# A change to a kernel

A Trainium2 kernel in raw Bass. Each change is traced through the code before it is run; then its result is given, and at the end why.

## The inputs

From the reference program:

~~~python
D_MODEL = 1024
BATCH = 1
SEQ = 512
DEPTH = 1
HEAD_DIM = 64
N_HEADS_SB = 8
N_HEADS_FOX = 8
D_SB = N_HEADS_SB * HEAD_DIM
D_FOX = N_HEADS_FOX * HEAD_DIM
D_FF = 2816
CONV_WIDTH = 3
Q_BLOCK = 128
LN_EPS = 1e-5
DEEPNORM_ALPHA = (2.0 * DEPTH) ** 0.25
DEEPNORM_BETA = (8.0 * DEPTH) ** -0.25
FORGET_BIAS_MEAN = 3.0
SPLIT_SIZES = (D_SB, D_SB, D_SB, D_FOX, D_FOX, D_FOX, N_HEADS_FOX, D_MODEL, D_MODEL)
SPLIT_POINTS = tuple(int(v) for v in np.cumsum(SPLIT_SIZES)[:-1])
N_IN = int(sum(SPLIT_SIZES))
kernel_name = 'hybrid_stickbreak_fox_convglu_deepnorm'
_drawn_inputs = setup_inputs
def setup_inputs(seed: int = 0) -> dict:
    key = jax.random.key(seed)
    ks = jax.random.split(key, 16)
    f32 = jnp.float32
    x = jax.random.normal(ks[0], (BATCH, SEQ, D_MODEL), f32)
    col_scale = np.ones((N_IN,), np.float32)
    bounds = (0,) + SPLIT_POINTS + (N_IN,)
    for idx in (2, 5):
        col_scale[bounds[idx]:bounds[idx + 1]] = DEEPNORM_BETA
    bias_offset = np.zeros((N_IN,), np.float32)
    bias_offset[bounds[6]:bounds[7]] = FORGET_BIAS_MEAN
    w_in = jax.random.normal(ks[1], (DEPTH, D_MODEL, N_IN), f32) * D_MODEL ** -0.5 * jnp.asarray(col_scale)
    b_in = 0.02 * jax.random.normal(ks[2], (DEPTH, N_IN), f32) + jnp.asarray(bias_offset)
    w_proj_sb = jax.random.normal(ks[3], (DEPTH, D_SB, D_MODEL), f32) * D_SB ** -0.5 * DEEPNORM_BETA
    w_proj_fox = jax.random.normal(ks[4], (DEPTH, D_FOX, D_MODEL), f32) * D_FOX ** -0.5 * DEEPNORM_BETA
    w_out = jax.random.normal(ks[5], (DEPTH, D_MODEL, D_MODEL), f32) * D_MODEL ** -0.5 * DEEPNORM_BETA
    ln1_g = 1.0 + 0.02 * jax.random.normal(ks[6], (DEPTH, D_MODEL), f32)
    ln1_b = 0.02 * jax.random.normal(ks[7], (DEPTH, D_MODEL), f32)
    w_up = jax.random.normal(ks[8], (DEPTH, D_MODEL, 2 * D_FF), f32) * D_MODEL ** -0.5
    w_conv = jax.random.normal(ks[9], (DEPTH, CONV_WIDTH, D_FF), f32) * CONV_WIDTH ** -0.5
    b_conv = 0.02 * jax.random.normal(ks[10], (DEPTH, D_FF), f32)
    w_down = jax.random.normal(ks[11], (DEPTH, D_FF, D_MODEL), f32) * D_FF ** -0.5 * DEEPNORM_BETA
    ln2_g = 1.0 + 0.02 * jax.random.normal(ks[12], (DEPTH, D_MODEL), f32)
    ln2_b = 0.02 * jax.random.normal(ks[13], (DEPTH, D_MODEL), f32)
    return {'x': x, 'w_in': w_in, 'b_in': b_in, 'w_proj_sb': w_proj_sb,
            'w_proj_fox': w_proj_fox, 'w_out': w_out, 'ln1_g': ln1_g, 'ln1_b': ln1_b,
            'w_up': w_up, 'w_conv': w_conv, 'b_conv': b_conv, 'w_down': w_down,
            'ln2_g': ln2_g, 'ln2_b': ln2_b}
def setup_inputs(seed=0):
    import zlib
    import numpy as np
    out = dict(_drawn_inputs(seed))
    spreads = {}
    factors = {'ln1_b': 2.741, 'b_conv': 8.0, 'ln2_g': 2.892, 'ln2_b': 2.747}
    for name, (base, spread) in spreads.items():
        noise = np.random.default_rng([zlib.crc32(name.encode()), seed]).standard_normal(out[name].shape)
        drawn = base * np.exp(spread * noise) if base else spread * noise
        out[name] = __import__('jax').numpy.asarray(drawn.astype(out[name].dtype))
    for name, factor in factors.items():
        out[name] = (out[name] * factor).astype(out[name].dtype)
    return out
~~~

## The kernel

This version passes the check below. Parts that the changes do not touch are left out, as marked.

~~~python
import concourse.bass as bass
from concourse import mybir
from contextlib import ExitStack
P = 128
D_MODEL = 1024
SEQ = 512
HEAD_DIM = 64
D_SB = 512
D_FOX = 512
N_FORGET = 8
D_FF = 2816
CONV_WIDTH = 3
LN_EPS = 1e-5
ALPHA = 2.0 ** 0.25
KB = D_MODEL // P
SB = SEQ // P
FB = D_FF // P
# ... lines 18 to 37 left out
FILLS = fills_of_halves()
# ... lines 39 to 49 left out
        last = fill_banks[-1][-1]
# ... lines 51 to 54 left out
FILL_BANKS, MIXED_BANKS = banks_of_halves()
QK_BLOCK = {(h // 2 + 1, index): FIRST[h] + k for h in range(HALVES) for k, (kind, index) in enumerate(FILLS[h])
            if kind == "qk"}
N_MERGE = FIRST[HALVES]
N_UP = N_MERGE + KB
N_DOWN = N_UP + 2 * FB
# ... lines 61 to 66 stand in the diff
COL_CW = COL_F + 1
COL_CB = COL_CW + CONV_WIDTH * FB
COL_SEL = COL_CB + FB
COL_MASK = COL_SEL + 6
N_COLS = COL_MASK + N_FORGET
KEY_OFF = [0, 640, 1024, 512]
QUERY_OFF = [896, 1024, 512, 0]
FLAT = 1280
MASKED = ([(768, 2)], [(384, 1), (1152, 1)])
def layer(nc, xT, x_tok, w_stream, w_out, cols, rows, square, out):
    f32, f32r, bf16 = mybir.dt.float32, mybir.dt.float32r, mybir.dt.bfloat16
    ACT, ALU, AX = mybir.ActivationFunctionType, mybir.AluOpType, mybir.AxisListType
    ds = bass.ds
    K = 1024
    area_w = (nc.sbuf_base + 63) // 64 * 64
    area_x, area_o, area_g = area_w + 32 * K, area_w + 64 * K, area_w + 96 * K
    area_a, area_c = area_w + 128 * K, area_w + 198 * K
    assert area_c + 5952 + 4 * K <= nc.sbuf_usable_end
    def at(name, shape, dt, offset):
        return nc.alloc_sbuf_tensor_at(name, shape, dt, offset=offset)
    w_raw = at("w_raw", [P, W_SLOTS, 1024], f32, area_w)
    w_lo = at("w_lo", [P, W_SLOTS, 1024], f32r, area_w)
    w_hi = at("w_hi", [P, W_SLOTS, 1024], f32r, area_w + 16 * K)
# ... lines 90 to 100 left out
    x1T_hi = at("x1T_hi", [P, KB, SEQ], f32r, area_o)
    x1T_lo = at("x1T_lo", [P, KB, SEQ], f32r, area_o + 16 * K)
# ... lines 103 to 132 left out
    o_sum = [at("sb_o_sum", [P, SEQ], f32, area_a + 64 * K), at("fx_o_sum", [P, SEQ], f32, area_a + 56 * K)]
    fx_p = at("fx_p", [P, FLAT], f32, area_a + 54 * K)
    fx_hi = at("fx_hi", [P, FLAT], f32r, area_a + 54 * K)
    fx_lo = at("fx_lo", [P, FLAT], f32r, area_a + 59 * K)
    vb_row = at("vb_row", [P, 1024], f32, area_a + 44 * K)
    sq_raw = at("sq_raw", [P, 3, P], f32, area_a + 54 * K)
    wout_hi = at("wout_hi", [P, KB, D_MODEL], f32r, area_a)
    wout_raw = at("wout_raw", [P, KB, D_MODEL], f32, area_a + 32 * K)
    wout_lo = at("wout_lo", [P, KB, D_MODEL], f32r, area_a + 32 * K)
    mg_t = at("mg_t", [P, 2, SEQ], f32, area_a + 64 * K)
    warm = at("warm", [P, SEQ], bf16, area_a)
# ... lines 144 to 149 stand in the diff
    ident_bf = at("ident_bf", [P, P], bf16, area_c + 2624 + 1536)
    mask_bf = at("mask_bf", [P, 2, P], bf16, area_c + 2624 + 1792)
    sb_mask = at("sb_mask", [P, 2, P], f32, area_c + 2624 + 512)
    fx_mask = at("fx_mask", [P, SEQ], f32, area_g + 26 * K)
    small = area_c + 2624 + 2816
    q_bias = at("q_bias", [P, 4 * PAIRS], f32, small)
# ... lines 156 to 167 left out
    def plain(ap):
        return ap.bitcast(f32)
    with ExitStack() as ctx:
        ps = ctx.enter_context(nc.psum_tensor("ps", [P, 8 * 512], f32))
        def bank(i):
            return ps[:, 512 * i:512 * (i + 1)]
        SB_PS, FX_PS = 0, 3 * 512
        def sem(name):
            return ctx.enter_context(nc.semaphore(name))
        raw_in = [sem(f"raw_in{i}") for i in range(W_SLOTS)]
# ... lines 178 to 186 left out
        hi_ready, lo_ready = sem("hi_ready"), sem("lo_ready")
        wout_hi_done, wout_split = sem("wout_hi_done"), sem("wout_split")
        block_done = sem("block_done")
# ... lines 190 to 214 left out
        mg_a, mg_b, mg_sum, mg_hi, merged = sem("mg_a"), sem("mg_b"), sem("mg_sum"), sem("mg_hi"), sem("merged")
        out_done = sem("out_done")
        ln_added, ln_stated, ln_aggred, ln_vared = sem("ln_added"), sem("ln_stated"), sem("ln_aggred"), sem("ln_vared")
        ln_logged, ln_rooted, ln_newton, ln_halved, ln_scale = (sem("ln_logged"), sem("ln_rooted"), sem("ln_newton"),
                                                                sem("ln_halved"), sem("ln_scale"))
        ln_gained, ln_done = sem("ln_gained"), sem("ln_done")
# ... lines 221 to 230 stand in the diff
        def other_rows(e):
            return rows_of(1 - e)
        def high_of(j, e):
            r = rows_of(e)
            return (sb_q, sb_k, fx_q)[j][e][r, :] if j < 3 else k_bias_rows[r, e, :]
        def f_columns(tile, half_):
# ... lines 237 to 242 stand in the diff
        def _(sp):
            def load(n, slot):
                sp.dma_start(w_raw[:, slot, :], w_stream[ds(n, 1), :, :].rearrange("o p c -> p (o c)")
                             if not isinstance(n, int) else w_stream[n, :, :]).then_inc(raw_in[slot], 16)
            def load_x(k):
                sp.dma_start(xT_raw[:, k, :], xT[k, :, :]).then_inc(x_in[k], 16)
            sp.dma_start(xT_raw[:, 0, :], xT[0, :, :]).then_inc(x_in[0], 16)
            sp.dma_start(w_raw[:, 0, 0:512], w_stream[0, :, 0:512]).then_inc(first_in, 16)
            sp.dma_start(w_raw[:, 0, 512:1024], w_stream[0, :, 512:1024]).then_inc(raw_in[0], 16)
# ... lines 252 to 256 left out
            sp.dma_start(col[:], cols).then_inc(const_in, 16)
            sp.dma_start(ident[:], square[:, 0, :]).then_inc(const_in, 16)
            sp.dma_start(sq_raw[:], square).then_inc(const_in, 16)
            sp.dma_start(vb_row[:], rows[0, :].partition_broadcast(P)).then_inc(vb_in, 16)
            def load_row(r):
                sp.dma_start(ln_rows[:, r, :], rows[1 + r, :].partition_broadcast(P)).then_inc(row_in[r], 16)
            def load_when_free(n):
                sp.wait_ge(block_done, n - (W_SLOTS - 1))
                load(n, n % W_SLOTS)
            def stack(b):
                for e in range(2):
                    own, other = rows_of(e), other_rows(e)
                    q, k = (sb_q[e], sb_k[e]) if b == 0 else (fx_q[e], fx_k[e])
                    k_other = k_lo[own, :] if b == 0 else k_bias_rows[own, e, :]
                    sp.dma_start(plain(q[other, :]), plain(q[own, :])).then_inc(stack_in[b], 16)
                    sp.dma_start(plain(k[other, :]), plain(k_other)).then_inc(stack_in[b], 16)
            for n in range(W_SLOTS, N_PAIR + 3):
                load_when_free(n)
                if n == N_PAIR + 2:
                    sp.wait_ge(qk_split, 2)
                    stack(0)
            for h in range(HALVES):
                pair = (h + 1) // 2
                for k in range(len(FILLS[h])):
                    load_when_free(FIRST[h] + 3 + k)
                    if h % 2 == 0 and k == 0:
                        sp.wait_ge(qk_split, pair * 4 + 4)
                        stack(1)
                    if h % 2 == 1 and h < TAIL and k == 2:
                        sp.wait_ge(qk_split, pair * 4 + 2)
                        stack(0)
            load_when_free(N_MERGE + 3)
            sp.wait_ge(fx_mixed, HALVES)
            for k in range(KB):
                if k == 3:
                    sp.wait_ge(o_split[0], HALVES)
                    sp.wait_ge(o_split[1], HALVES)
                sp.dma_start(wout_raw[:, k, :], w_out[P * k:P * (k + 1), :]).then_inc(wout_in[k], 16)
                if k % 2 == 1:
                    load_when_free(N_MERGE + 4 + k // 2)
            for s in range(SB):
                load_when_free(N_UP + s)
                sp.wait_ge(merged, FREE_MERGE + 2 * s + 2)
                sp.dma_start(x1[:, s, :], x_tok[P * s:P * (s + 1), :]).then_inc(tok_in[s], 16)
# ... lines 301 to 309 stand in the diff
            for r in range(2, 4):
                load_row(r)
            sp.wait_ge(block_done, N_DOWN)
            for k in range(RESIDENT):
                sp.dma_start(r_raw[:, k, :], w_stream[N_RESIDENT + k, :, :]).then_inc(last_in[k], 16)
            n_loop = (N_RESIDENT - N_DOWN - 4) // 4
            with sp.Fori(0, n_loop) as i:
                for j in range(4):
                    sp.wait_ge(block_done, 4 * i + (N_DOWN + 1 + j))
                    load(4 * i + (N_DOWN + 4 + j), (N_DOWN + j) % 4)
            for n in range(N_DOWN + 4 + 4 * n_loop, N_RESIDENT):
                load_when_free(n)
            for s in range(SB):
                for half_ in range(2):
                    cs = slice(512 * half_, 512 * (half_ + 1))
                    sp.wait_ge(ln_done, 2 * (SB + s) + half_ + 1)
                    sp.dma_start(out[P * s:P * (s + 1), cs], x1[:, s, cs]).then_inc(stored, 16)
            sp.wait_ge(stored, 16 * 2 * SB)
        @block.gpsimd
        def _(pool):
            def low(n, slot):
                pool.wait_ge(hi_ready, n + 1)
                for half_ in range(2):
                    cs = slice(512 * half_, 512 * (half_ + 1))
                    lo = nc.gpsimd.tensor_tensor(w_lo[:, slot, cs], w_raw[:, slot, cs], plain(w_hi[:, slot, cs]),
                                                 ALU.subtract)
                lo.then_inc(lo_ready, 1)
            def v_low(pair):
                for b in range(2):
                    pool.wait_ge(v_hi_done, pair * 2 + (b + 1))
                    nc.gpsimd.tensor_tensor(v_parts[:, b, :, :, 1, :], v_of_pair(pair, b),
                                            plain(v_parts[:, b, :, :, 0, :]), ALU.subtract).then_inc(v_split, 1)
# ... lines 342 to 346 left out
            pool.wait_ge(hi_ready, N_F + 1)
            nc.gpsimd.tensor_tensor(f_columns(w_hi, 1), f_columns(w_raw, 1), plain(f_columns(w_hi, 0)),
                                    ALU.subtract).then_inc(lo_ready, 1)
# ... lines 350 to 352 left out
            for h in range(HALVES):
                for n in range(FIRST[h] + 3, FIRST[h + 1] + 3):
                    if n <= N_MERGE:
                        low(n, n % 4)
                    if h % 2 == 0 and n == FIRST[h] + 3:
                        v_low(h // 2)
            low(N_MERGE + 1, (N_MERGE + 1) % 4)
            with pool.Fori(0, 2) as i:
                for j in range(4):
                    d = 4 * i + j
                    low(4 * i + (N_MERGE + 2 + j), (N_MERGE + 2 + j) % 4)
                    pool.wait_ge(wout_hi_done, d + 1)
                    row_block = (slice(None), ds(d, 1))
                    nc.gpsimd.tensor_tensor(wout_lo[row_block].rearrange("p o c -> p (o c)"),
# ... lines 367 to 377 stand in the diff
                nc.gpsimd.tensor_tensor(r_lo[:, k, :], r_raw[:, k, :], plain(r_hi[:, k, :]),
                                        ALU.subtract).then_inc(lo_ready, 1)
        @block.scalar
        def _(act):
            def table(index):
                act.add_instruction(mybir.InstLoadActFuncSet(
                    name=nc.get_next_instruction_name(), act_func_set_id=index,
                    engine=mybir.EngineType.Activation))
            def arrived(n, slot, turn):
                act.wait_ge(raw_in[slot], turn * 16 + 16)
            def high(n, slot, turn, used):
                arrived(n, slot, turn)
                if used is not None:
                    act.wait_ge(block_done, used)
                nc.scalar.activation(w_hi[:, slot, :], w_raw[:, slot, :], ACT.Copy).then_inc(hi_ready, 1)
            def high_in_order(n):
                high(n, n % 4, n // 4, n - 3 if n >= 4 else None)
            table(SET_LN_EXP)
            for k in range(KB):
                act.wait_ge(x_in[k], 16)
                nc.scalar.activation(xT_hi[:, k, :], xT_raw[:, k, :], ACT.Copy).then_inc(xhi_ready, 1)
# ... lines 399 to 402 left out
                nc.scalar.activation(w_hi[:, 0, 512:1024], w_raw[:, 0, 512:1024], ACT.Copy).then_inc(hi_ready, 1)
            arrived(N_F, N_F % 4, N_F // 4)
            act.wait_ge(block_done, N_F - 3)
            nc.scalar.activation(f_columns(w_hi, 0), f_columns(w_raw, 0), ACT.Copy).then_inc(hi_ready, 1)
# ... lines 407 to 418 left out
            def read_qk(pair, j, bank_, done, free):
# ... lines 420 to 422 left out
                biases, scale = (q_bias, HEAD_DIM ** -0.5) if j % 2 == 0 else (col, 1.0)
                read = nc.scalar.activation(qk_t[:, j % 2, :], bank(bank_), ACT.Identity,
                                            bias=biases[:, ds(pair * 4 + j, 1)], scale=scale)
                if pair == 0:
                    for e in range(2):
                        r = rows_of(e)
                        read = nc.scalar.activation(high_of(j, e), bank(bank_)[r, :], ACT.Identity,
                                                    bias=biases[r, ds(j, 1)], scale=scale)
# ... lines 431 to 437 left out
            def read_fill(h, k):
                kind, index = FILLS[h][k]
                if kind == "gate":
                    act.wait_ge(block_done, FIRST[h] + k + 1)
                    nc.scalar.activation(g_all[:, index, :], bank(FILL_BANKS[h][k]), ACT.Identity,
                                         bias=col[:, COL_G + index:COL_G + index + 1]).then_inc(block_read, 1)
# ... lines 444 to 450 left out
            def half(h):
# ... lines 452 to 468 left out
                for r in range(SB):
                    off, width = QUERY_OFF[r], P * (r + 1)
                    nc.scalar.activation(fx_p[:, off:off + width], fx_p[:, off:off + width], ACT.Exp,
                                         bias=fx_nmax[:, r:r + 1], scale=-1.0,
# ... lines 473 to 513 left out
            for d in range(KB):
# ... lines 515 to 519 left out
                nc.scalar.activation(wout_hi[:, d, :], wout_raw[:, d, :], ACT.Copy).then_inc(wout_hi_done, 1)
# ... lines 521 to 523 left out
            def root(k):
                act.wait_ge(ln_aggred, k + 1)
                nc.scalar.activation(ln_log[:], bn_mv[:, 1:2], ACT.Ln, bias=ln_eps[:]).then_inc(ln_logged, 1)
                act.wait_ge(ln_logged, k + 1)
                nc.scalar.activation(ln_r0[:], ln_log[:], ACT.Exp, scale=-0.5).then_inc(ln_rooted, 1)
            table(SET_LN_EXP)
            def x1_high(s):
                for half_ in range(2):
                    act.wait_ge(x1_turned, 2 * s + half_ + 1)
                    nc.scalar.activation(x1T_hi[:, 4 * half_:4 * half_ + 4, P * s:P * (s + 1)],
                                         bank(2 * s + half_).rearrange("p (k c) -> p k c", c=P),
                                         ACT.Copy).then_inc(x1_hi_done, 1)
# ... lines 536 to 538 left out
                root(s)
            x1_high(SB - 1)
            table(SET_GELU)
            def a_high(f, slot):
                act.wait_ge(act_ready, f + (FREE_ACT + 1))
                if not isinstance(f, int) or W_SLOTS <= f < FB - 1:
# ... lines 545 to 569 stand in the diff
                high_in_order(N_DOWN + f + 3)
            n_loop = (N_RESIDENT - N_DOWN - 5) // 4
            with act.Fori(0, n_loop) as i:
                for j in range(4):
                    a_high(4 * i + (j + 4), j)
                    m = N_DOWN + 2 + j + 3
                    high(None, m % 4, i + m // 4, 4 * i + (m - 3))
            assert N_DOWN + 4 * n_loop + 5 == N_RESIDENT
            for k in range(RESIDENT):
                act.wait_ge(last_in[k], 16)
                nc.scalar.activation(r_hi[:, k, :], r_raw[:, k, :], ACT.Copy).then_inc(hi_ready, 1)
# ... lines 581 to 585 left out
        def _(dve):
            def split_lo(out_lo, whole, part_hi):
                return nc.vector.tensor_tensor(out_lo, whole, plain(part_hi), ALU.subtract)
            nc.vector.memset(warm[:], 0.0).then_inc(warm_set, 1)
            dve.wait_ge(first_in, 16)
            nc.vector.tensor_copy(w_hi[:, 0, 0:512], w_raw[:, 0, 0:512]).then_inc(first_hi, 1)
            for k in range(KB):
                dve.wait_ge(xhi_ready, k + 1)
                split_lo(xT_lo[:, k, :], xT_raw[:, k, :], xT_hi[:, k, :]).then_inc(xlo_ready, 1)
# ... lines 595 to 623 left out
            nc.vector.tensor_tensor(f_log[:], f_min[:], f_e[:], ALU.subtract).then_inc(f_logged, 1)
            dve.wait_ge(f_logged, 1)
            nc.vector.tensor_tensor_scan(f_cum[:], f_log[:], f_zero[:], 0.0, ALU.add, ALU.add).then_inc(f_cumed, 1)
# ... lines 627 to 629 left out
            split_lo(f_lo[:], f_cum[:], f_hi[:]).then_inc(f_lo_done, 1)
            dve.wait_ge(f_lo_done, 1)
            def forget_rows(k, c0, sides):
                nc.vector.tensor_scalar(f_tmp[:], plain(f_lo[:]), col[:, c0 + 1:c0 + 2], col[:, c0 + 2:c0 + 3],
                                        ALU.mult, ALU.add).then_inc(f_part, 1)
                dve.wait_ge(f_part, k + 1)
                for side, r in sides:
                    nc.vector.scalar_tensor_tensor(side, plain(f_hi[r, :]), col[r, c0:c0 + 1], f_tmp[r, :],
                                                   ALU.mult, ALU.add).then_inc(f_ready, 1)
            def select_bias(h, e):
                other = other_rows(e)
                nc.vector.tensor_scalar(q_bias_rows[other, e, :], f_lhs[other, :], col[other, ds(COL_MASK + h, 1)],
                                        None, ALU.mult).then_inc(sel_ready, 1)
            def split_qk(j, m, read):
                dve.wait_ge(block_read, read)
                whole = qk_t[:, j % 2, :]
                halves = [(rows_of(e), e) for e in range(2)]
                hi = [high_of(j, e) for e in range(2)]
                if m >= 4:
                    for r, e in halves:
                        last = nc.vector.tensor_copy(hi[e], whole[r, :])
                    last.then_inc(qk_hi_done, 1)
                    dve.wait_ge(qk_hi_done, m - 3)
                for r, e in halves:
                    lo = (sb_ql[e][r, :], k_lo[r, :], q_bias_rows[r, e, :], fx_k[e][r, :])[j]
# ... lines 655 to 662 stand in the diff
            select_bias(0, 0)
            for j in range(2, 4):
                split_qk(j, j, j + 1)
            def split_next(h, j):
                pair = h // 2 + 1
                if h % 2 == 0 or pair == PAIRS:
# ... lines 669 to 684 left out
            def sb_sums(h, rs=range(SB)):
                dve.wait_ge(sb_relued, h + 1)
                dve.wait_ge(sb_lned, h + 1)
                for r in rs:
                    keys = slice(QUERY_OFF[r], QUERY_OFF[r] + P * (r + 1))
                    nc.vector.tensor_tensor_scan(sb_t[:, keys][:, ::-1], sb_t[:, keys][:, ::-1], sb_r[:, keys][:, ::-1],
                                                 0.0, ALU.add, ALU.add).then_inc(sb_summed, 1)
            def mask_sb(h):
                dve.wait_ge(sb_scored, h + 1)
                for first, step in ((768, 128), (384, 768)):
                    blocks = ps[:, SB_PS + first:SB_PS + first + 2 * step].rearrange("p (a c) -> p a c", a=2)[:, :, 0:P]
# ... lines 696 to 769 left out
            def ln_norm(s, k, gain):
# ... lines 771 to 776 left out
                nc.vector.scalar_tensor_tensor(x1[:, s, :], x1[:, s, :], bn_mv[:, 0:1], ln_rows[:, gain, :],
                                               ALU.subtract, ALU.mult).then_inc(ln_gained, 1)
                dve.wait_ge(ln_vared, k + 1)
                dve.wait_ge(ln_rooted, k + 1)
                nc.vector.scalar_tensor_tensor(ln_nt[:], ln_r0[:], ln_r0[:], ln_var[:], ALU.mult,
                                               ALU.mult).then_inc(ln_newton, 1)
                dve.wait_ge(ln_newton, k + 1)
                nc.vector.tensor_scalar(ln_nt[:], ln_nt[:], -0.5, 1.5, ALU.mult, ALU.add).then_inc(ln_halved, 1)
                dve.wait_ge(ln_halved, k + 1)
                nc.vector.tensor_tensor(ln_r[:], ln_nt[:], ln_r0[:], ALU.mult).then_inc(ln_scale, 1)
# ... lines 787 to 790 left out
                for half_ in range(2):
                    part = half_of(s, half_)
                    nc.vector.scalar_tensor_tensor(part, part, ln_r[:],
                                                   ln_rows[:, gain + 1, 512 * half_:512 * (half_ + 1)],
                                                   ALU.mult, ALU.add).then_inc(ln_done, 1)
            def x1_low(s):
                for half_ in range(2):
                    dve.wait_ge(x1_hi_done, 2 * s + half_ + 1)
                    where = (slice(None), slice(4 * half_, 4 * half_ + 4), slice(P * s, P * (s + 1)))
                    split_lo(x1T_lo[where], bank(2 * s + half_).rearrange("p (k c) -> p k c", c=P),
                             x1T_hi[where]).then_inc(x1_split, 1)
            for s in range(SB):
                dve.wait_ge(tok_in[s], 16)
                ln_add(s, s, 0, 2 * s)
                if s > 0:
                    x1_low(s - 1)
                ln_add(s, s, 1, 2 * s + 1)
                ln_norm(s, s, 0)
# ... lines 809 to 836 stand in the diff
                    a_low(4 * i + (j + 2), (j + 2) % 4)
            for f in range(2 + 4 * n_loop, FB):
                a_low(f, a_slot(f))
            for s in range(SB):
                for half_ in range(2):
                    ln_add(s, SB + s, half_, DOWN_BANKS[s][half_])
                ln_norm(s, SB + s, 2)
        @block.tensor
        def _(pe):
            def product(out_, lhs, rhs, start=False, stop=False):
                return nc.tensor.matmul(out_, lhs, rhs, start=start, stop=stop, skip_group_check=True)
            def split_product(out_, l_hi, l_lo, r_hi, r_lo, start, stop):
                product(out_, l_hi, r_hi, start=start)
                product(out_, l_hi, r_lo)
                return product(out_, l_lo, r_hi, stop=stop)
            def weight_ready(n):
                pe.wait_ge(lo_ready, n + 1)
            def column_block(n, slot, bank_, ks=range(KB)):
# ... lines 855 to 859 left out
                if KB - 1 in ks:
                    last.then_inc(block_done, 1)
# ... lines 862 to 907 left out
            def half(h):
# ... lines 909 to 925 left out
                def turned(base, weights):
                    for r in range(SB):
                        for c in range(r + 1):
                            o = base + KEY_OFF[c] + P * (r - c)
                            last = nc.tensor.transpose(
                                ps[:, o:o + P], weights[:, QUERY_OFF[r] + P * c:QUERY_OFF[r] + P * (c + 1)], ident[:])
                    return last
# ... lines 933 to 1003 left out
            def out_part(s, half_, ks):
                for k in ks:
# ... lines 1006 to 1008 left out
                    ms = (slice(None), k, slice(P * s, P * (s + 1)))
# ... lines 1010 to 1021 left out
            def up(n, slot, bank_, start, end):
                weight_ready(n)
                for k in range(KB):
                    w = (slice(None), slot, slice(P * k, P * (k + 1)))
                    last = split_product(bank(bank_)[:, start:end], w_hi[w], w_lo[w], x1T_hi[:, k, start:end],
                                         x1T_lo[:, k, start:end], k == 0 and start == 0, k == KB - 1)
                if end == SEQ:
                    last.then_inc(block_done, 1)
            most = SEQ // 2
            pe.wait_ge(x1_split, SB)
            up(N_UP, N_UP % 4, 0, 0, most)
            up(N_UP + 1, (N_UP + 1) % 4, 1, 0, most)
            turn(SB - 1)
            up(N_UP + 2, (N_UP + 2) % 4, 2, 0, most)
            pe.wait_ge(x1_split, 2 * SB)
# ... lines 1037 to 1048 stand in the diff
                return split_product(bank(DOWN_BANKS[s][half_]), a_hi[as_], a_lo[as_], w_part_hi[ws], w_part_lo[ws],
                                     isinstance(f, int) and f == 0, isinstance(f, int) and f == FB - 1)
            for tokens in ((0, 1), (2, 3)):
                for f in range(2):
                    pe.wait_ge(a_split, f + 1)
                    weight_ready(f + N_DOWN)
                    for s in tokens:
                        if s >= 2:
                            pe.wait_ge(act_ready, FREE_ACT + FB - 3 + s)
                        for half_ in range(2):
                            last = down(s, half_, f, f, w_hi, w_lo, (N_DOWN + f) % 4)
                    if s == SB - 1:
                        last.then_inc(block_done, 1)
            def down_block(f, place):
# ... lines 1063 to 1067 left out
                last.then_inc(block_done, 1)
            n_loop = (FB - RESIDENT - 2) // 4
# ... lines 1070 to 1139 left out
~~~

## The check

Each version is built for the chip and then run in the instruction-level simulator with its race detector on. The run must end, and the outputs must be finite and agree with the reference within bounds. A version can fail by a data race, a semaphore race, a deadlock, NaN or inf, wrong values, a read of memory that it has not written, or a refusal by the build. The simulator fills memory that was never written with NaN and refuses most reads of bytes that still belong to an earlier tile.

## Change 1, to the kernel above

~~~diff
--- before.py
+++ after.py
@@ -61,6 +61,9 @@
 N_BLOCKS = N_DOWN + FB
 W_SLOTS = 4
 RESIDENT = 5
+S_FROM, S_END = 2, FB // 2 - 1
+N_S = S_END - S_FROM
+T_ORDER = (1, 6, 3, 4, 7)
 COL_QK = 0
 COL_G = COL_QK + 4 * PAIRS
 COL_F = COL_G + NG
@@ -144,6 +147,19 @@
     aT = at("aT", [P, FB, SEQ], f32, area_a)
     conv = at("conv", [P, 2, SEQ], f32, area_a + 44 * K)
     gelu = at("gelu", [P, 2, SEQ], f32, area_a + 48 * K)
+    s_at = {2: area_x, 5: area_x + 8 * K, 1: area_x + 16 * K, 6: area_x + 24 * K, 7: area_g + 16 * K}
+    s_raw = {m: at(f"s_raw{m}", [P, KB // 2, SEQ // 2], f32, s_at[m]) for m in s_at}
+    s_lo = {m: at(f"s_lo{m}", [P, KB // 2, SEQ // 2], f32r, s_at[m]) for m in s_at}
+    s_hi = {m: at(f"s_hi{m}", [P, KB // 2, SEQ // 2], f32r, s_at[m] + 4 * K) for m in s_at}
+    t_raw = {m: at(f"t_raw{m}", [P, 512], f32, area_a + (52 + 2 * i) * K) for i, m in enumerate(T_ORDER)}
+    t_lo = {m: at(f"t_lo{m}", [P, 512], f32r, area_a + (52 + 2 * i) * K) for i, m in enumerate(T_ORDER)}
+    t_hi = {m: at(f"t_hi{m}", [P, 512], f32r, area_a + (62 + 2 * i) * K if i < 4 else area_c + 5952)
+            for i, m in enumerate(T_ORDER)}
+    m_two = at("m_two", [P, SEQ // 2], f32, area_c + 5952 + 2 * K)
+    m_up = at("m_up", [P, SEQ // 2], f32, area_c + 5952 + 2 * K)
+    m_sum = at("m_sum", [P, SEQ // 2], f32, area_c + 5952 + 3 * K)
+    m_gate = at("m_gate", [P, SEQ // 2], f32, area_c + 5952 + 3 * K)
+    m_both = at("m_both", [P, SEQ // 2], f32, area_c)
     f_lhs = at("f_lhs", [P, SEQ], f32, area_c)
     col = at("col", [P, N_COLS], f32, area_c + 2048)
     ident = at("ident", [P, P], f32, area_c + 2048 + 576)
@@ -221,10 +237,16 @@
         x1_turned, x1_hi_done, x1_split = sem("x1_turned"), sem("x1_hi_done"), sem("x1_split")
         cv_biased, cv_one, cv_done, gelu_done = sem("cv_biased"), sem("cv_one"), sem("cv_done"), sem("gelu_done")
         act_ready, a_hi_done, a_split = sem("act_ready"), sem("a_hi_done"), sem("a_split")
+        s_part, s_summed, s_hi_done, s_split = sem("s_part"), sem("s_summed"), sem("s_hi_done"), sem("s_split")
+        t_summed, t_hi_done, t_split = sem("t_summed"), sem("t_hi_done"), sem("t_split")
+        m1_done, m3_done, m7_done = sem("m1_done"), sem("m3_done"), sem("m7_done")
+        m2_copied, m25_added, m1_less = sem("m2_copied"), sem("m25_added"), sem("m1_less")
+        m3_added, up_done, m4_added, gate_done = sem("m3_added"), sem("up_done"), sem("m4_added"), sem("gate_done")
         STACK = 4 * 16
         N_RESIDENT = N_BLOCKS - RESIDENT
         FREE_MERGE = 4
         FREE_ACT = 2
+        S_ORDER = (2, 5, 1, 6, 7)
         block = ctx.enter_context(nc.Block())
         def rows_of(e):
             return slice(HEAD_DIM * e, HEAD_DIM * (e + 1))
@@ -237,6 +259,11 @@
             return tile[:, N_F % 4, :].rearrange("p (k c) -> p k c", c=P)[:, :, HEAD_DIM * half_:HEAD_DIM * (half_ + 1)]
         def v_of_pair(pair, b):
             return v_all[:, :, ds(pair * P + D_SB * b, P)].rearrange("p s (e d) -> p s e d", e=2)
+        HALF = SEQ // 2
+        GATE_SLOT, UP_SLOT = (N_UP + 2) % 4, (N_UP + 3) % 4
+        C11, C21, C12, C22, M1 = (ps[:, c:c + HALF] for c in (1024, 1024 + HALF, 3 * 512, 5 * 512, 6 * 512))
+        def x_quarter(tile, keys, tokens):
+            return tile[:, 4 * keys:4 * keys + 4, HALF * tokens:HALF * (tokens + 1)]
         def a_slot(f):
             return f % W_SLOTS if f < FB - 1 else W_SLOTS
         @block.sync
@@ -301,9 +328,14 @@
                 if s < 2:
                     load_row(s)
             n_loop = (N_DOWN + 3 - N_UP - 4) // 4
-            with sp.Fori(0, n_loop) as i:
+            assert n_loop == S_END
+            for n in range(N_UP + 4, N_UP + 4 + 4 * S_FROM):
+                load_when_free(n)
+            with sp.Fori(S_FROM, S_END) as i:
                 for j in range(4):
                     sp.wait_ge(block_done, 4 * i + (N_UP + 1 + j))
+                    if j == 2:
+                        sp.wait_ge(t_summed, 5 * i + (5 - 5 * S_FROM))
                     load(4 * i + (N_UP + 4 + j), (N_UP + j) % 4)
             for n in range(N_UP + 4 + 4 * n_loop, N_DOWN + 4):
                 load_when_free(n)
@@ -367,11 +399,27 @@
                                             wout_raw[row_block].rearrange("p o c -> p (o c)"),
                                             plain(wout_hi[row_block].rearrange("p o c -> p (o c)")),
                                             ALU.subtract).then_inc(wout_split, 1)
-            n_loop = (N_RESIDENT - N_UP - 2) // 4
+            for n in range(N_UP + 2, N_UP + 4 * S_FROM + 2):
+                low(n, n % 4)
+            with pool.Fori(S_FROM, S_END) as i:
+                pool.wait_ge(hi_ready, 4 * i + (N_UP + 3))
+                nc.gpsimd.tensor_tensor(w_hi[:, GATE_SLOT, 512:1024], w_raw[:, GATE_SLOT, 0:512],
+                                        plain(w_hi[:, GATE_SLOT, 0:512]), ALU.subtract).then_inc(lo_ready, 1)
+                pool.wait_ge(hi_ready, 4 * i + (N_UP + 4))
+                nc.gpsimd.tensor_tensor(w_hi[:, UP_SLOT, 0:512], w_raw[:, UP_SLOT, 512:1024],
+                                        plain(w_hi[:, UP_SLOT, 512:1024]), ALU.subtract).then_inc(lo_ready, 1)
+                for j, m in enumerate(T_ORDER):
+                    pool.wait_ge(t_hi_done, 5 * i + (j + 1 - 5 * S_FROM))
+                    nc.gpsimd.tensor_tensor(t_lo[m][:], t_raw[m][:], plain(t_hi[m][:]),
+                                            ALU.subtract).then_inc(t_split, 1)
+                for j in range(4, 6):
+                    low(4 * i + (N_UP + j), (N_UP + j) % 4)
+            first = N_UP + 4 * S_END + 2
+            n_loop = (N_RESIDENT - first) // 4
             with pool.Fori(0, n_loop) as i:
                 for j in range(4):
-                    low(4 * i + (N_UP + 2 + j), (N_UP + 2 + j) % 4)
-            for n in range(N_UP + 2 + 4 * n_loop, N_RESIDENT):
+                    low(4 * i + (first + j), (first + j) % 4)
+            for n in range(first + 4 * n_loop, N_RESIDENT):
                 low(n, n % 4)
             for k in range(RESIDENT):
                 pool.wait_ge(hi_ready, N_RESIDENT + k + 1)
@@ -545,25 +593,63 @@
                     act.wait_ge(block_done, f + (N_DOWN - W_SLOTS + 1))
                 nc.scalar.activation(a_hi[:, slot, :], aT[:, ds(f, 1), :].rearrange("p o c -> p (o c)"),
                                      ACT.Copy).then_inc(a_hi_done, 1)
-            def up_pair(i):
-                for j in range(2):
-                    f = 2 * i + j
-                    for g in range(2):
-                        m = N_UP + 2 * j + g + 3
-                        high(None, m % 4, i + m // 4, 4 * i + (m - 3))
-                    act.wait_ge(block_done, 4 * i + (N_UP + 2 * j + 1))
-                    act.wait_ge(act_ready, f + 1)
-                    nc.scalar.activation(conv[:, j, :], bank(2 * j), ACT.Identity,
-                                         bias=col[:, ds(COL_CB + f, 1)],
-                                         scale=col[:, ds(f * CONV_WIDTH + (COL_CW + CONV_WIDTH - 1), 1)]
-                                         ).then_inc(cv_biased, 1)
-                    act.wait_ge(cv_done, f + 1)
-                    nc.scalar.activation(gelu[:, j, :], conv[:, j, :], ACT.Gelu).then_inc(gelu_done, 1)
-            with act.Fori(0, FB // 2 - 1) as i:
-                up_pair(i)
+            def gated_up(f, j, ready, count):
+                act.wait_ge(ready, count)
+                act.wait_ge(act_ready, f + 1)
+                nc.scalar.activation(conv[:, j, :], bank(2 * j), ACT.Identity,
+                                     bias=col[:, ds(COL_CB + f, 1)],
+                                     scale=col[:, ds(f * CONV_WIDTH + (COL_CW + CONV_WIDTH - 1), 1)]
+                                     ).then_inc(cv_biased, 1)
+                act.wait_ge(cv_done, f + 1)
+                nc.scalar.activation(gelu[:, j, :], conv[:, j, :], ACT.Gelu).then_inc(gelu_done, 1)
+            def plain_up(f):
+                gated_up(f, f % 2, block_done, N_UP + 2 * f + 1)
+            def sums_high(ms):
+                for m in ms:
+                    act.wait_ge(s_summed, S_ORDER.index(m) + 1)
+                    nc.scalar.activation(s_hi[m][:], s_raw[m][:], ACT.Copy).then_inc(s_hi_done, 1)
+            high_in_order(N_UP + 3)
+            high_in_order(N_UP + 4)
+            sums_high(S_ORDER[:3])
+            plain_up(0)
+            high_in_order(N_UP + 5)
+            if S_FROM > 1:
+                high_in_order(N_UP + 6)
+            sums_high(S_ORDER[3:])
+            plain_up(1)
+            for i in range(1, S_FROM):
+                for n in range(N_UP + 4 * i + 3, N_UP + 4 * i + 5):
+                    high_in_order(n)
+                plain_up(2 * i)
+                for n in range(N_UP + 4 * i + 5, N_UP + 4 * i + 6 + (i < S_FROM - 1)):
+                    high_in_order(n)
+                plain_up(2 * i + 1)
+            with act.Fori(S_FROM, S_END) as i:
+                for g, (slot, own) in enumerate(((GATE_SLOT, slice(0, 512)), (UP_SLOT, slice(512, 1024)))):
+                    n = N_UP + 2 + g
+                    arrived(None, slot, i + n // 4)
+                    act.wait_ge(block_done, 4 * i + (n - 3))
+                    nc.scalar.activation(w_hi[:, slot, own], w_raw[:, slot, own], ACT.Copy).then_inc(hi_ready, 1)
+                for j, m in enumerate(T_ORDER):
+                    act.wait_ge(t_summed, 5 * i + (j + 1 - 5 * S_FROM))
+                    nc.scalar.activation(t_hi[m][:], t_raw[m][:], ACT.Copy).then_inc(t_hi_done, 1)
+                gated_up(2 * i, 0, block_done, 4 * i + (N_UP + 1))
+                act.wait_ge(block_done, 4 * i + (N_UP + 3))
+                nc.scalar.activation(m_two[:], C21, ACT.Copy).then_inc(m2_copied, 1)
+                for j in range(4, 6):
+                    n = N_UP + j
+                    high(None, n % 4, i + n // 4, 4 * i + (n - 3))
+                gated_up(2 * i + 1, 1, gate_done, i + (1 - S_FROM))
+            high_in_order(N_DOWN - 2)
+            high_in_order(N_DOWN - 1)
+            act.wait_ge(m7_done, N_S)
             a_high(0, 0)
             a_high(1, 1)
-            up_pair(FB // 2 - 1)
+            high_in_order(N_DOWN)
+            plain_up(FB - 2)
+            high_in_order(N_DOWN + 1)
+            high_in_order(N_DOWN + 2)
+            plain_up(FB - 1)
             table(SET_LN_EXP)
             for f in range(2):
                 a_high(f + 2, f + 2)
@@ -655,8 +741,8 @@
                     last = split_lo(lo, whole[r, :], hi[e])
                 last.then_inc(qk_split, 1)
             split_qk(0, 0, 1)
+            split_qk(1, 1, 2)
             forget_rows(0, COL_SEL, [(k_bias_rows[other_rows(e), e, :], other_rows(e)) for e in range(2)])
-            split_qk(1, 1, 2)
             dve.wait_ge(f_ready, 2)
             forget_rows(1, COL_SEL + 3, [(f_lhs[:], slice(0, P))])
             dve.wait_ge(f_ready, 3)
@@ -809,28 +895,108 @@
             x1_low(SB - 1)
             dve.wait_ge(x1_split, 2 * SB - 2)
             dve.sem_inc(act_ready, FREE_ACT)
-            def up_pair(i):
-                for j in range(2):
-                    f = 2 * i + j
-                    for t, (before, after) in ((1, (cv_biased, cv_one)), (2, (cv_one, cv_done))):
-                        dve.wait_ge(before, f + 1)
-                        nc.vector.scalar_tensor_tensor(
-                            conv[:, j, t:SEQ], ps[:, 512 * 2 * j:512 * (2 * j + 1) - t],
-                            col[:, ds(f * CONV_WIDTH + (COL_CW + CONV_WIDTH - 1 - t), 1)], conv[:, j, t:SEQ],
-                            ALU.mult, ALU.add).then_inc(after, 1)
-                    dve.wait_ge(gelu_done, f + 1)
-                    dve.wait_ge(block_done, 4 * i + (N_UP + 2 * j + 2))
-                    nc.vector.tensor_tensor(aT[:, ds(f, 1), :].rearrange("p o c -> p (o c)"), bank(2 * j + 1),
-                                            gelu[:, j, :], ALU.mult).then_inc(act_ready, 1)
+            def taps(f, j):
+                for t, (before, after) in ((1, (cv_biased, cv_one)), (2, (cv_one, cv_done))):
+                    dve.wait_ge(before, f + 1)
+                    nc.vector.scalar_tensor_tensor(
+                        conv[:, j, t:SEQ], ps[:, 512 * 2 * j:512 * (2 * j + 1) - t],
+                        col[:, ds(f * CONV_WIDTH + (COL_CW + CONV_WIDTH - 1 - t), 1)], conv[:, j, t:SEQ],
+                        ALU.mult, ALU.add).then_inc(after, 1)
+            def times_up(f, j, ready, count):
+                dve.wait_ge(gelu_done, f + 1)
+                dve.wait_ge(ready, count)
+                nc.vector.tensor_tensor(aT[:, ds(f, 1), :].rearrange("p o c -> p (o c)"), bank(2 * j + 1),
+                                        gelu[:, j, :], ALU.mult).then_inc(act_ready, 1)
+            def times_halves(f, count):
+                dve.wait_ge(gelu_done, f + 1)
+                dve.wait_ge(up_done, count)
+                halves = ps[:, 3 * 512:7 * 512].rearrange("p (t c) -> p t c", t=2)[:, :, 0:HALF]
+                nc.vector.tensor_tensor(aT[:, ds(f, 1), :].rearrange("p o (t c) -> p (o t) c", t=2), halves,
+                                        gelu[:, 1, :].rearrange("p (t c) -> p t c", t=2),
+                                        ALU.mult).then_inc(act_ready, 1)
+            def plain_up(f):
+                taps(f, f % 2)
+                times_up(f, f % 2, block_done, N_UP + 2 * f + 2)
+            def blocks(ap):
+                return ap.rearrange("p k (s c) -> p k s c", c=P)
+            def turned(keys):
+                banks = ps[:, 4 * 512:8 * 512].rearrange("p (s b k c) -> p b k s c", s=2, b=2, c=P)
+                return banks[:, keys, :, :, :]
+            def x_sum(m):
+                hi = lambda keys, tokens=0: blocks(plain(x_quarter(x1T_hi, keys, tokens)))
+                lo = lambda keys, tokens=0: blocks(plain(x_quarter(x1T_lo, keys, tokens)))
+                whole = blocks(s_raw[m][:])
+                steps = {2: ((turned(0), hi(1, 1), ALU.add), (whole, lo(1, 1), ALU.add)),
+                         5: ((hi(0), hi(1), ALU.add), (whole, lo(0), ALU.add), (whole, lo(1), ALU.add)),
+                         1: ((turned(1), hi(0), ALU.add), (whole, lo(0), ALU.add)),
+                         6: ((turned(0), hi(0), ALU.subtract), (whole, lo(0), ALU.subtract)),
+                         7: ((hi(1), turned(1), ALU.subtract), (whole, lo(1), ALU.add))}
+                for i, (a, b, op) in enumerate(steps[m]):
+                    done = sum(len(steps[n]) - 1 for n in S_ORDER[:S_ORDER.index(m)]) + i
+                    if i > 0:
+                        dve.wait_ge(s_part, done)
+                    nc.vector.tensor_tensor(whole, a, b, op).then_inc(
+                        s_part if i < len(steps[m]) - 1 else s_summed, 1)
+            def x_sum_low(m):
+                dve.wait_ge(s_hi_done, S_ORDER.index(m) + 1)
+                split_lo(s_lo[m][:], s_raw[m][:], s_hi[m][:]).then_inc(s_split, 1)
+            def w_sums(i):
+                for slot in (GATE_SLOT, UP_SLOT):
+                    dve.wait_ge(raw_in[slot], 16 * i + (16 * ((N_UP + 2 + (slot == UP_SLOT)) // 4) + 16))
+                b11, b21 = (w_raw[:, GATE_SLOT, 512 * k:512 * (k + 1)] for k in range(2))
+                b12, b22 = (w_raw[:, UP_SLOT, 512 * k:512 * (k + 1)] for k in range(2))
+                for m, a, b, op in ((1, b11, b22, ALU.add), (6, b11, b12, ALU.add), (3, b12, b22, ALU.subtract),
+                                    (4, b21, b11, ALU.subtract), (7, b21, b22, ALU.add)):
+                    nc.vector.tensor_tensor(t_raw[m][:], a, b, op).then_inc(t_summed, 1)
+            def first_products(i, count):
+                dve.wait_ge(m2_copied, count)
+                dve.wait_ge(block_done, 4 * i + (N_UP + 4))
+                nc.vector.tensor_tensor(m_sum[:], C12, m_two[:], ALU.add).then_inc(m25_added, 1)
+            def other_products(count):
+                dve.wait_ge(m25_added, count)
+                dve.wait_ge(m1_done, count)
+                nc.vector.tensor_tensor(m_both[:], M1, m_sum[:], ALU.subtract).then_inc(m1_less, 1)
+                dve.wait_ge(m1_less, count)
+                dve.wait_ge(m3_done, count)
+                nc.vector.tensor_tensor(m_up[:], C12, m_both[:], ALU.add).then_inc(m3_added, 1)
+                dve.wait_ge(m3_added, count)
+                nc.vector.tensor_tensor(C22, C22, m_up[:], ALU.add).then_inc(up_done, 1)
+                dve.wait_ge(m7_done, count)
+                nc.vector.tensor_tensor(m_gate[:], C21, m_both[:], ALU.add).then_inc(m4_added, 1)
+                dve.wait_ge(m4_added, count)
+                nc.vector.tensor_tensor(C11, C11, m_gate[:], ALU.add).then_inc(gate_done, 1)
             def a_low(f, slot):
                 dve.wait_ge(a_hi_done, f + 1)
                 split_lo(a_lo[:, slot, :], aT[:, ds(f, 1), :].rearrange("p o c -> p (o c)"),
                          a_hi[:, slot, :]).then_inc(a_split, 1)
-            with dve.Fori(0, FB // 2 - 1) as i:
-                up_pair(i)
+            dve.wait_ge(x1_split, 2 * SB)
+            for m in S_ORDER[:3]:
+                x_sum(m)
+            taps(0, 0)
+            x_sum_low(S_ORDER[0])
+            times_up(0, 0, block_done, N_UP + 2)
+            for m in S_ORDER[1:3]:
+                x_sum_low(m)
+            for m in S_ORDER[3:]:
+                x_sum(m)
+            taps(1, 1)
+            x_sum_low(S_ORDER[3])
+            times_up(1, 1, block_done, N_UP + 4)
+            x_sum_low(S_ORDER[4])
+            for f in range(2, 2 * S_FROM):
+                plain_up(f)
+            with dve.Fori(S_FROM, S_END) as i:
+                w_sums(i)
+                taps(2 * i, 0)
+                first_products(i, i + (1 - S_FROM))
+                times_up(2 * i, 0, block_done, 4 * i + (N_UP + 2))
+                other_products(i + (1 - S_FROM))
+                taps(2 * i + 1, 1)
+                times_halves(2 * i + 1, i + (1 - S_FROM))
             a_low(0, 0)
             a_low(1, 1)
-            up_pair(FB // 2 - 1)
+            plain_up(FB - 2)
+            plain_up(FB - 1)
             n_loop = (FB - 3) // 4
             with dve.Fori(0, n_loop) as i:
                 for j in range(4):
@@ -1037,12 +1203,46 @@
             for n in range(N_UP, N_UP + 3):
                 up(n, n % 4, n - N_UP, most, SEQ)
             up(N_UP + 3, (N_UP + 3) % 4, 3, 0, SEQ)
-            with pe.Fori(1, FB // 2) as i:
-                for j in range(2):
-                    pe.wait_ge(act_ready, 2 * i + (j + 1))
-                    for g in range(2):
-                        m = 2 * j + g
-                        up(4 * i + (N_UP + m), (N_UP + m) % 4, m, 0, SEQ)
+            def plain_up(f, j):
+                pe.wait_ge(act_ready, f + 1)
+                for g in range(2):
+                    m = 2 * j + g
+                    up(2 * f + (N_UP + g), (N_UP + m) % 4, m, 0, SEQ)
+            def seven_products(i):
+                count = i + (1 - S_FROM)
+                def times(out_, w_high, w_low, x_high, x_low, start=True):
+                    for k in range(KB // 2):
+                        c = slice(P * k, P * (k + 1))
+                        last = split_product(out_, w_high[:, c], w_low[:, c], x_high[:, k, :], x_low[:, k, :],
+                                             start and k == 0, False)
+                    return last
+                def of_sums(m, out_, start=True):
+                    pe.wait_ge(t_split, 5 * i + (T_ORDER.index(m) + 1 - 5 * S_FROM))
+                    pe.wait_ge(s_split, S_ORDER.index(m) + 1)
+                    return times(out_, t_hi[m], t_lo[m], s_hi[m], s_lo[m], start)
+                def of_x(m, out_, keys, tokens):
+                    pe.wait_ge(t_split, 5 * i + (T_ORDER.index(m) + 1 - 5 * S_FROM))
+                    return times(out_, t_hi[m], t_lo[m], x_quarter(x1T_hi, keys, tokens), x_quarter(x1T_lo, keys, tokens),
+                                 False)
+                pe.wait_ge(act_ready, 2 * i + 2)
+                weight_ready(4 * i + (N_UP + 2))
+                pe.wait_ge(s_split, 2)
+                times(C21, w_hi[:, GATE_SLOT, 0:512], w_hi[:, GATE_SLOT, 512:1024], s_hi[2], s_lo[2]).then_inc(block_done, 1)
+                weight_ready(4 * i + (N_UP + 3))
+                times(C12, w_hi[:, UP_SLOT, 512:1024], w_hi[:, UP_SLOT, 0:512], s_hi[5], s_lo[5]).then_inc(block_done, 1)
+                of_sums(1, M1).then_inc(m1_done, 1)
+                of_sums(6, C22)
+                pe.wait_ge(m25_added, count)
+                of_x(3, C12, 0, 0).then_inc(m3_done, 1)
+                of_x(4, C21, 1, 1)
+                of_sums(7, C11, False).then_inc(m7_done, 1)
+            for f in range(2, 2 * S_FROM):
+                plain_up(f, f % 2)
+            with pe.Fori(S_FROM, S_END) as i:
+                plain_up(2 * i, 0)
+                seven_products(i)
+            for f in range(FB - 2, FB):
+                plain_up(f, f % 2)
             def down(s, half_, f, slot_a, w_part_hi, w_part_lo, slot_w):
                 as_ = (slice(None), slot_a, slice(P * s, P * (s + 1)))
                 ws = (slice(None), slot_w, slice(512 * half_, 512 * (half_ + 1)))
~~~

### Trace

1. Hunks in order.
 - Constants `S_FROM=2`, `S_END=10`, `N_S=8`, `T_ORDER`.
 - New tiles: `s_*` in area_x and area_g, `t_*` at area_a+52K upward, `m_*` in area_c.
 - 17 semaphores, `S_ORDER`, slot names, PSUM names C11/C21 (bank 2), C12 (3), C22 (5), M1 (6).
 - SP: static loads, then `Fori(2,10)` with a `t_summed` wait.
 - Pool: lows of half slots into `w_hi`, and `t_lo`.
 - ACT: `gated_up`, `sums_high`, `t_hi`, `m_two`, and a new wait on `m7_done`.
 - DVE: `split_qk(1, 1, 2)` moved ahead of `forget_rows(0, ...)`; `x_sum`, `w_sums`, `first_products`, `other_products`, `times_halves`.
 - PE: `plain_up` and `seven_products`.

2. Is the algebra right? With A11 = keys 0/tokens 0, A12 = keys 1/tokens 0, A21 = keys 0/tokens 1, A22 = keys 1/tokens 1, and B from gate (b11, b21) and up (b12, b22), the products are M1=(A11+A22)(b11+b22), M2=(A21+A22)b11, M3=A11(b12−b22), M4=A22(b21−b11), M5=(A11+A12)b22, M6=(A21−A11)(b11+b12), M7=(A12−A22)(b21+b22). `x_sum` matches each: for 7, `hi(1) - turned(1)`, then `+ lo(1)`. `turned` covers banks 4 to 7 as (s, b, k, c), the layout of `bank(2 * s + half_)` for s=2,3. Then `m_sum`=M5+M2, `m_both`=M1−M5−M2, `m_up`=M1−M2+M3, C22=M6+`m_up`, `m_gate`=M1−M5+M4, C11=M7+`m_gate`. C12=M5+M3 and C21=M2+M4. All four are correct.

3. Do the two regions of bank 2 disturb each other? `times(C21, ...)` has start True, which clears the written-bits of the whole bank, as the Trainium skill's PSUM page states. M4 adds to C21, whose bits M2 set. M7 goes to C11 with start False; its bits were cleared by M2 and no matmul has written those columns since, so it overwrites and then accumulates. No second start occurs in bank 2 within the trip. Banks 3, 5 and 6 each have one start. This closes.

4. Do engines meet in a bank? After M2 the PE writes banks 3, 6, 5 while ACT copies C21 (bank 2). M3 into bank 3 waits `m25_added`, which follows `m2_copied` and DVE's read of C12. M1 is read after `m1_done` while PE is on banks other than 6. C12 and C22 are touched after `m3_done`, when PE is on bank 2. C21 and C11 are touched after `m7_done`. Then ACT reads bank 2 after `gate_done`. M2 of the next trip waits `act_ready >= 2*i+2`: `FREE_ACT`=2 plus 2i multiplies, so `times_halves(2i-1)` is done and banks 2, 3, 5 are free; M1's read came earlier in DVE's chain through `m1_less`. No conflict.

5. Could PE overwrite banks 5 and 6 before `x_sum(6)` and `x_sum(7)` read them? M1 itself waits only `s_split` 3. At i=2, however, `act_ready >= 6` needs `plain_up(3)` on DVE, which comes after every `x_sum_low`. Closed.

6. DVE operand rule: at most one PSUM tensor input. `x_sum` pairs `turned` with SBUF; `C12 + m_two`, `M1 - m_sum`, `C22 + m_up`, `halves * gelu` each have one. `x_sum` has three free dims, as the kernel's `v_low` operands do. Outputs to PSUM are f32. `s_part` counts: sums 2, 5, 1, 6, 7 have 1, 2, 1, 1, 1 partial steps, and `done` gives 1; 2, 3; 4; 5; 6. Each is met by the preceding instruction.

7. Order of `hi_ready`: ACT does N_UP+3, 4, 5, 6, then 7, 8, then 9 only (`i < S_FROM - 1` is false). Trip i=2 does 10, 11, 12, 13; i=9 ends with 40, 41; then 42, 43, N_DOWN, N_DOWN+1, N_DOWN+2, and the old loop goes on at N_DOWN+3. Pool does N_UP+2..9, then 10 to 13 per trip up to 41, then `first`=N_UP+42. Both are contiguous with `lo_ready` and `weight_ready`. `block_done` gains two in `plain_up` and two (M2, M5) in `seven_products`, so it stays four per trip.

8. Slot reuse. SP loads N_UP+4..11 statically; i=2 loads 12..15, i=9 loads 40..43, then 44..47 follow. Load 14 replaces gate block 10: `block_done >= N_UP+11` means M2 is done, and `t_summed >= 5` means all five DVE sums read the raw data. Load 15 is covered by that same wait plus N_UP+12. Pool's reads of raw precede `lo_ready`, hence M2 and M5. Pool's lows go to unused halves of `w_hi`, so DVE's `w_raw` reads are not overwritten. `arrived` uses turn `i + n//4`, and DVE's `16*i + ...` gives the same value.

9. `t_lo` lies on `t_raw`. Does `w_sums(i+1)` overwrite it under PE? DVE waited `m7_done`, the last product, in `other_products(i)`. `t_hi` is rewritten after the next `t_summed`, so also after it. `m_up` shares `m_two`: `m25_added` is waited before the write, and ACT's next copy follows `gate_done` and a `block_done` ordered after `times_halves`, which waited `up_done`. `m_gate` shares `m_sum`, written after `m1_less`. `m_both` lies on `f_lhs`, from the attention phase.

10. Space: `t_raw` ends at area_a+62K, `t_hi` at +70K = area_c, and the fifth at area_c+5952..+8000; `m_two` and `m_sum` end at area_c+5952+4096, the limit already asserted. The earlier tenants of area_x, area_g+16K and area_c+5952 are in lines left out. DVE's `x1_split >= 2*SB` follows the LN1 chain and the output projection, and reloading of resident weights waits `block_done` N_DOWN, after every product. ACT's `m7_done >= 8` stands before `a_high(0, 0)`. Liveness of a hidden LN tile there remains the unseen risk.

11. Deadlock, trip i=2: ACT `t_hi` needs `w_sums`, which follows DVE `plain_up(3)`, which needs ACT's gelu(3), issued earlier. `taps(4)` needs `cv_biased` from ACT after `t_hi`. PE M2 needs `act_ready` 6, already coming. ACT copies C21 after gelu(4); DVE then adds, PE continues, DVE finishes `gate_done`, ACT reads bank 2. ACT's highs of 12 and 13 need only `block_done` 9 and 10. No cycle. At the tail, `high_in_order(N_DOWN)` waits N_UP+41, reached by `plain_up(20)`, whose weights are already split; `plain_up(21)` waits `act_ready` 22, given by f=19. No cycle.

12. Tail banks: the down phase starts after `plain_up(21)`, so f=19 has read banks 3 and 5. Tokens 2 and 3 wait `act_ready` 23 and 24. The moved `split_qk(1, 1, 2)` waits only `block_read` 2; `forget_rows` writes the other rows and its `f_ready` waits still follow. The printed lines show no dependence of that read on it.

13. Every count and lifetime that is printed closes. The riskiest new access is M7 written without a start beside live C21 in bank 2; `times(C21, ...)` with its start closes it. The remaining risk is a hidden tenant under the new SBUF tiles. The forecast is a pass.

Verdict before the run: it passes the check (chance of passing: 85 in 100).

### Result

The version passed the check. It also gave the right result on a Trainium2 chip.

## Why change 1 passed

A near version failed with a data race:

~~~text
PsumBankConflict: PSUM bank conflict (core 0): Activation READ(ps) and the earlier PE WRITE(ps) both use PSUM bank 2, partitions 0-31, and nothing orders them: the earlier instruction is PE instruction #2162 and engine Activation is only synchronized with PE instructions through #2143.
Prior Instruction I-5300 :  PE Matmult out=[dt.float32@ps_set+1024:[[4096, 128], [1, 256]]] in=[dt.float32r@s_hi1_128_set+512:[[1024, 128], [1, 256]], dt.float32r@t_hi1_141_set+256:[[512, 128], [1, 128]]] start_tensor_calc=False stop_tensor_calc=False tile_size=(128, 128) tile_position=(0, 0) 
[cut]
~~~

From that version to this one (the hunks that bear on the fault; 6 others are left out):

~~~diff
--- before.py
+++ after.py
@@ -262,5 +262,5 @@
         HALF = SEQ // 2
         GATE_SLOT, UP_SLOT = (N_UP + 2) % 4, (N_UP + 3) % 4
-        C11, C21, C12, C22 = (ps[:, 1024 + HALF * i:1024 + HALF * (i + 1)] for i in range(4))
+        C11, C21, C12, C22, M1 = (ps[:, c:c + HALF] for c in (1024, 1024 + HALF, 3 * 512, 5 * 512, 6 * 512))
         def x_quarter(tile, keys, tokens):
             return tile[:, 4 * keys:4 * keys + 4, HALF * tokens:HALF * (tokens + 1)]
@@ -1211,26 +1217,24 @@
                                              start and k == 0, False)
                     return last
-                def of_sums(m, out_):
+                def of_sums(m, out_, start=True):
                     pe.wait_ge(t_split, 5 * i + (T_ORDER.index(m) + 1 - 5 * S_FROM))
                     pe.wait_ge(s_split, S_ORDER.index(m) + 1)
-                    return times(out_, t_hi[m], t_lo[m], s_hi[m], s_lo[m])
+                    return times(out_, t_hi[m], t_lo[m], s_hi[m], s_lo[m], start)
                 def of_x(m, out_, keys, tokens):
                     pe.wait_ge(t_split, 5 * i + (T_ORDER.index(m) + 1 - 5 * S_FROM))
-                    return times(out_, t_hi[m], t_lo[m], x_quarter(x1T_hi, keys, tokens), x_quarter(x1T_lo, keys, tokens))
+                    return times(out_, t_hi[m], t_lo[m], x_quarter(x1T_hi, keys, tokens), x_quarter(x1T_lo, keys, tokens),
+                                 False)
                 pe.wait_ge(act_ready, 2 * i + 2)
                 weight_ready(4 * i + (N_UP + 2))
                 pe.wait_ge(s_split, 2)
-                times(C21, w_hi[:, GATE_SLOT, 0:512], w_hi[:, GATE_SLOT, 512:1024], s_hi[2], s_lo[2],
-                      start=True).then_inc(block_done, 1)
+                times(C21, w_hi[:, GATE_SLOT, 0:512], w_hi[:, GATE_SLOT, 512:1024], s_hi[2], s_lo[2]).then_inc(block_done, 1)
                 weight_ready(4 * i + (N_UP + 3))
-                times(C12, w_hi[:, UP_SLOT, 512:1024], w_hi[:, UP_SLOT, 0:512], s_hi[5], s_lo[5],
-                      start=True).then_inc(block_done, 1)
-                of_sums(1, C11).then_inc(m1_done, 1)
+                times(C12, w_hi[:, UP_SLOT, 512:1024], w_hi[:, UP_SLOT, 0:512], s_hi[5], s_lo[5]).then_inc(block_done, 1)
+                of_sums(1, M1).then_inc(m1_done, 1)
                 of_sums(6, C22)
                 pe.wait_ge(m25_added, count)
                 of_x(3, C12, 0, 0).then_inc(m3_done, 1)
-                of_x(4, C21, 1, 1).then_inc(m4_done, 1)
-                pe.wait_ge(m1_less, count)
-                of_sums(7, C11).then_inc(m7_done, 1)
+                of_x(4, C21, 1, 1)
+                of_sums(7, C11, False).then_inc(m7_done, 1)
             for f in range(2, 2 * S_FROM):
                 plain_up(f, f % 2)
~~~

The place most easily broken is PSUM bank 2 between product 2 and product 4. `nc.scalar.activation(m_two[:], C21, ACT.Copy)` waits only for the `block_done` of product 2, while PE runs on into product 1. The rule comes from the message and the PSUM page of the Trainium skill: two engines must not be in one bank and quadrant at once, even at different columns.

The near version put `C11, C21, C12, C22` at `1024 + HALF * i`, so C11 and C21 shared bank 2, and `of_sums(1, C11)` wrote there with no wait on ACT's read of the bank. The message names that write: `ps_set+1024`, operands `s_hi1` and `t_hi1`. The ACT READ is likely the copy into `m_two`; its operand is not printed. ACT being synchronized only through #2143 fits the wait for product 2.

Here M1 lies at `6 * 512`, so `of_sums(1, M1)` writes bank 6 and `of_sums(6, C22)` bank 5. PE returns to bank 2 only after `pe.wait_ge(m25_added, count)`, which DVE raises after `m2_copied`. Moving C22 from bank 3 to bank 5 also keeps product 6 off DVE's read of C12; that second clash was likely in the near version, not run. M7 starts later in bank 2 with `False`, and C21's sum, complete after M4, survives.

The trace in hindsight. The forecast was right. Step 4 decided it: PE on banks 3, 6 and 5 during the copy of C21, and `m25_added` before bank 3 or 2 is written again. Step 13 ranks the written-bits of M7 as the top risk; the near version's failure was the bank sharing that step 4 closes.

Step 5, "M1 itself waits only s_split 3", is false: `of_sums` also waits on `t_split`, for product 1 at i=2 a count of 1. Step 11, "need only `block_done` 9 and 10", is false: `high` also calls `arrived`, a wait on `raw_in`. Step 4, "when PE is on bank 2", is incomplete: PE may by then be in banks 0 and 1 with the next trip's `plain_up`, whose `act_ready` count `times_up(2 * i, ...)` has already given. None of these changes the verdict. The hidden tenants of step 10 rested on left-out lines; the passing simulator run and the right result on the chip show no harm from them there.

To carry over. When several matmul outputs are packed into half banks, check for each evacuating read which bank PE writes next without waiting for that read, since disjoint columns of one bank still conflict.
